# A change to a kernel

A Trainium2 kernel in Tile. Each change is traced through the code before it is run; then its result is given, and at the end why.

## The inputs

From the reference program:

~~~python
D_MODEL = 1024
BATCH = 1
SEQ = 256
DEPTH = 2
DIFF_QK_DIM = 64
DIFF_V_DIM = 2 * DIFF_QK_DIM
N_DIFF_HEADS = (D_MODEL // 2) // DIFF_V_DIM
DIFF_WIDTH = N_DIFF_HEADS * DIFF_V_DIM
SG_GROUP_DIM = 128
N_SG_GROUPS = (D_MODEL // 2) // SG_GROUP_DIM
SG_WIDTH = N_SG_GROUPS * SG_GROUP_DIM
MIX_WIDTH = DIFF_WIDTH + SG_WIDTH
CHUNK = 128
QK_COLS = N_DIFF_HEADS * 2 * DIFF_QK_DIM
IN_COLS = 2 * QK_COLS + DIFF_WIDTH + 2 * SG_WIDTH
ROPE_THETA = 10000.0
Q_BLOCK = 128
N_EXPERT_GROUPS = 4
EXPERTS_PER_GROUP = 8
N_EXPERTS = N_EXPERT_GROUPS * EXPERTS_PER_GROUP
TOP_K_IN_GROUP = 2
D_EXPERT = 512
DEEPNORM_ALPHA = (2.0 * DEPTH) ** 0.25
DEEPNORM_BETA = (8.0 * DEPTH) ** -0.25
LN_EPS = 1e-5
ADA_SCALE = 0.1
kernel_name = "hymba_diffattn_sgmlp_hmoe_deepnorm"
~~~

The reference program's inputs, by name, type and shape:

~~~text
x: float32 [1, 256, 1024]
c: float32 [1, 1024]
w_ada: float32 [2, 1024, 6144]
b_ada: float32 [2, 6144]
w_in: float32 [2, 1024, 2560]
lambda_q1: float32 [2, 64]
lambda_k1: float32 [2, 64]
lambda_q2: float32 [2, 64]
lambda_k2: float32 [2, 64]
subln_g: float32 [2, 128]
sg_ln_g: float32 [2, 4, 128]
sg_ln_b: float32 [2, 4, 128]
w_spatial: float32 [2, 4, 128, 128]
b_spatial: float32 [2, 4, 128]
w_out: float32 [2, 1024, 1024]
ln1_g: float32 [2, 1024]
ln1_b: float32 [2, 1024]
w_group: float32 [2, 1024, 4]
b_group: float32 [2, 4]
w_router: float32 [2, 4, 1024, 8]
b_router: float32 [2, 4, 8]
w_gate: float32 [2, 32, 1024, 512]
w_up: float32 [2, 32, 1024, 512]
w_down: float32 [2, 32, 512, 1024]
ln2_g: float32 [2, 1024]
ln2_b: float32 [2, 1024]
~~~

## The kernel

This version passes the check below. Parts that the changes do not touch are left out, as marked.

~~~python
import math
from contextlib import ExitStack
import concourse.bass as bass
import concourse.tile as tile
from concourse import mybir
from concourse._compat import with_exitstack
F32 = mybir.dt.float32
BF16 = mybir.dt.bfloat16
I32 = mybir.dt.int32
AF = mybir.ActivationFunctionType
ALU = mybir.AluOpType
AX = mybir.AxisListType
PSUM = bass.MemoryType.PSUM
P = 128
# ... lines 15 to 21 left out
def kernel_body(
    ctx: ExitStack,
    tc: tile.TileContext,
    x, c, w_ada, b_ada, w_in, lambda_q1, lambda_k1, lambda_q2, lambda_k2, subln_g,
    sg_ln_g, sg_ln_b, w_spatial, b_spatial, w_out, ln1_g, ln1_b, w_group, b_group,
    w_router, b_router, w_gate, w_up, w_down, ln2_g, ln2_b, rope_cos, rope_sin,
    out,
):
    nc = tc.nc
    V, S, G, T = nc.vector, nc.scalar, nc.gpsimd, nc.tensor
    L = w_in.shape[0]
    D = x.shape[2]
    NT = x.shape[1]
    NTC = NT // P
    KD = D // P
    DE = w_gate.shape[3]
    KF = DE // P
    NE = w_gate.shape[1]
    NG = w_group.shape[2]
    EG = NE // NG
    NQ = NE // 4
    H = 4
    ALPHA = (2.0 * L) ** 0.25
# ... lines 45 to 47 left out
    const = ctx.enter_context(tc.tile_pool(name="const", bufs=1))
    small_pool = ctx.enter_context(tc.tile_pool(name="small", bufs=1))
    TWO = ("mx", "smx", "sgst", "bnst", "mv", "rs", "nm", "attss", "attrs", "adaraw", "cn",
           "rs_vln", "rs_yln", "rs_tln", "rs_vat", "rs_yat", "rs_tat")
    class small:
        @staticmethod
        def tile(shape, dt, tag, name):
            return small_pool.tile(shape, dt, tag=tag, name=name, bufs=2 if tag in TWO else 1)
    rows = ctx.enter_context(tc.tile_pool(name="rows", bufs=1))
    pa = ctx.enter_context(tc.tile_pool(name="pa", bufs=2, space=PSUM))
    py = ctx.enter_context(tc.tile_pool(name="py", bufs=4, space=PSUM))
    pm = ctx.enter_context(tc.tile_pool(name="pm", bufs=2, space=PSUM))
    stream = []
    def add(key, src):
        stream.append((key, src))
    def add_k(keys_srcs, halves=(0, 1)):
# ... lines 64 to 71 stand in the diff
    def add_out(l):
        for hf in (1, 0):
            for h in range(2):
# ... lines 75 to 111 stand in the diff
    held, slot_of, taken = {}, {}, {}
    counts = {}
    pos = {"issued": 0, "done": 0}
    later = []
    def pump(limit=RING):
# ... lines 117 to 123 stand in the diff
                    taken[key[1], e] = nc.values_load(counts[key[1]][0:1, e:e + 1],
                                                      engines=[mybir.EngineType.SP], min_val=0, max_val=NT)
                nc.sync.dma_start(v, src, cond=taken[key[1], e] > 0)
            else:
                nc.sync.dma_start(v, src)
            held[key] = v
            pos["issued"] += 1
# ... lines 131 to 133 left out
    def done(*keys):
        for key in keys:
            held.pop(key)
            free.append(slot_of.pop(key))
            pos["done"] += 1
        pump()
    class Work:
# ... lines 141 to 143 left out
        def tile(self, shape, dt, tag, name, bufs=None):
            return self.pool.tile(shape, dt, tag=tag, name=f"{name}_{self.name}", bufs=bufs or self.sizes.get(tag, 1))
    def front_pool(l):
        return Work(f"front{l}", {"t2": 3, "aT": 2})
# ... lines 148 to 151 left out
    X = const.tile([P, NTC, KD, P], F32, name="X")
    fp = front_pool(0)
    xin = fp.tile([P, NTC, D], F32, tag="hT", name="xin")
    def Xn(tci, half=None):
        v = X[:, tci] if half is None else X[:, tci, :, half * 64:(half + 1) * 64]
        return v.rearrange("t k p -> t p k")
    badac = const.tile([P, L, 6, KD], F32, name="badac")
# ... lines 159 to 161 left out
    for tci in range(NTC):
        nc.sync.dma_start(xin[:, tci, :], x[0, tci * P:(tci + 1) * P, :])
    nc.sync.dma_start(badac, b_ada.rearrange("l (s p k) -> p l s k", s=6, k=KD))
    ident = const.tile([P, P], F32, name="ident")
    G.memset(ident, 0.0)
    G.affine_select(ident, ident, pattern=[[-1, P]], base=0, channel_multiplier=1,
                    compare_op=ALU.not_equal, fill=1.0)
    identb = const.tile([P, P], BF16, name="identb")
    V.tensor_copy(identb, ident)
    maskb = const.tile([P, P], BF16, name="maskb")
    G.memset(maskb, 0.0)
    G.affine_select(maskb, maskb, pattern=[[-1, P]], base=0, channel_multiplier=1,
                    compare_op=ALU.is_ge, fill=-3.0e37)
    onesb = const.tile([P, P], BF16, name="onesb")
    G.memset(onesb, 1.0)
    upper = const.tile([P, P], BF16, name="upper")
    G.memset(upper, 1.0)
    G.affine_select(upper, upper, pattern=[[1, P]], base=0, channel_multiplier=-1,
                    compare_op=ALU.is_gt, fill=0.0)
    iota = const.tile([P, SLOTS], F32, name="iota")
    G.iota(iota, pattern=[[1, SLOTS]], base=-int(OFF), channel_multiplier=0,
           allow_small_or_imprecise_dtypes=True)
    desc = const.tile([P, 8], F32, name="desc")
    G.iota(desc, pattern=[[-1, 8]], base=8, channel_multiplier=0, allow_small_or_imprecise_dtypes=True)
    onec = const.tile([P, 1], F32, name="onec")
# ... lines 187 to 200 left out
        G.affine_select(rws, rws, pattern=[[0, 1]], base=-r, channel_multiplier=1,
                        compare_op=ALU.not_equal, fill=1.0)
    G.affine_select(rws, rws, pattern=[[0, 1]], base=R_ADA - 1, channel_multiplier=-1,
                    compare_op=ALU.is_ge, fill=1.0)
# ... lines 205 to 224 left out
        G.affine_select(wsp, wsp, pattern=[[0, 4], [-1, P]], base=0, channel_multiplier=1,
                        compare_op=ALU.is_ge, fill=0.0)
        ps = pm.tile([P, 4, P], F32, tag="m", name=f"wTps{l}")
# ... lines 228 to 231 left out
    def setup_loads(fp):
# ... lines 233 to 249 left out
        gst = fp.tile([1, 2, 2, L * 64], F32, tag="gr", name="lamst")
# ... lines 251 to 258 left out
        def reorder(l, rg, rr):
            G.tensor_copy(wrs[l][:, :, 0:NG], rg)
            G.tensor_copy(wrs[l][:, :, NG:].rearrange("p k (g e) -> p g k e", g=NG), rr)
        for l in range(L):
            st = fp.tile([P, 3 * P], F32, tag="aT", name=f"rst{l}")
            rg = st[:, 0:KD * NG].rearrange("p (k g) -> p k g", g=NG)
            dma(rg, w_group[l].rearrange("(p k) g -> p k g", k=KD))
            rr = st[:, P:P + KD * NE].rearrange("p (g k e) -> p g k e", g=NG, e=EG)
# ... lines 267 to 269 left out
    def setup_compute():
        lst = stage.pop("lam")
        sm = const.tile([1, 2, L], F32, name="lamsm")
        for i in range(2):
            V.tensor_tensor(lst[i][:, 0, :], lst[i][:, 0, :], lst[i][:, 1, :], op=ALU.mult)
            V.tensor_reduce(sm[:, i, :], lst[i][:, 0, :].rearrange("o (l f) -> o l f", l=L), axis=AX.X, op=ALU.add)
        ex = const.tile([1, 2, L], F32, name="lamex")
        S.activation(ex, sm, AF.Exp)
        lr = const.tile([1, L], F32, name="lamrow")
        V.tensor_tensor(lr, ex[:, 1, :], ex[:, 0, :], op=ALU.subtract)
        for l in range(L):
            V.tensor_scalar_add(lr[:, l:l + 1], lr[:, l:l + 1], -lam_init(l))
        stage["lr"] = lr
    def setup_lambda():
        lr = stage.pop("lr")
        ps = pm.tile([P, 512], F32, tag="m", name="lamps")
        T.matmul(ps[:, 0:L], onec[0:1, :].to_broadcast([1, P]), lr, start=True, stop=True)
        V.tensor_copy(lam, ps[:, 0:L])
    def scale_rows(fp):
        rw = stage["rw"]
        V.tensor_scalar_mul(rw, rw, rws)
        four = fp.tile([NROW, 4, 32], F32, tag="aT", name="four")
        V.tensor_copy(four, ident[0:NROW, 0:32].unsqueeze(1).to_broadcast([NROW, 4, 32]))
        stage["four"] = four
    def split_rows(fp):
        rw, four = stage.pop("rw"), stage.pop("four")
        for c0 in (0, 512):
            sl = slice(c0, c0 + 512)
            ps = pm.tile([P, 512], F32, tag="m", name="rwps")
# ... lines 299 to 301 left out
            r1 = fp.tile([P, 512], F32, tag="t2", name="rwr")
# ... lines 303 to 306 left out
    def spread(ps, r, c0, n, start, stop):
        T.matmul(ps, pick3[:, r:r + 1].to_broadcast([P, ps.shape[0]]), rw3[:, c0:c0 + n], start=start, stop=stop)
    csl = const.tile([P, KD], F32, name="csl")
    S.activation(csl, cT, AF.Silu)
    def cs(k):
        return csl[:, k:k + 1].to_broadcast([P, 32])
    S.preload_act_table_set(LNEXP)
    modc = const.tile([P, L, 4, KD], F32, name="modc")
# ... lines 315 to 332 stand in the diff
        S.copy(r, ps)
        raw = small.tile([P, 2, KD], F32, tag="adaraw", name=f"adaraw{l}_{first}")
        for k0 in (0, 4):
            tp = pm.tile([64, 4, 2, 2, 32], F32, tag="m", name="adaT")
            for k in range(4):
                T.transpose(tp[:, k].rearrange("p w h c -> p (w h c)"), r[:, k0 + k::KD], ident)
            for h in range(2):
# ... lines 340 to 418 stand in the diff
        S.copy(r, ps)
        return r
    def gate_finish(full, r):
        for h in range(2):
            ps2 = pm.tile([P, 512], F32, tag="m", name="gtps")
            T.matmul(ps2, selg[:, h:h + 1].to_broadcast([P, P]), r, start=True, stop=True)
            S.activation(full[:, h * 512:(h + 1) * 512], ps2, AF.Identity, bias=onec)
    def rescale_step(h, r, op):
        ps = pm.tile([P, 512], F32, tag="m", name="rsps")
        spread(ps, r, h * 512, 512, True, True)
        for tci in range(NTC):
            V.tensor_tensor(Xn(tci, h), Xn(tci, h), ps.rearrange("t (p k) -> t p k", k=KD), op=op)
    def rescale(rg, rb):
        for h in range(2):
            rescale_step(h, rg, ALU.mult)
            rescale_step(h, rb, ALU.add)
    def affine_cols(l, sub):
        gc = small.tile([P, KD], F32, tag=f"gc{sub}", name=f"gc{l}_{sub}")
        bc = small.tile([P, KD], F32, tag=f"bc{sub}", name=f"bc{l}_{sub}")
# ... lines 438 to 443 left out
        V.tensor_tensor(bc, b, gc, op=ALU.mult)
        V.tensor_tensor(bc, bc, sh, op=ALU.add)
        V.tensor_tensor(gc, gc, g, op=ALU.mult)
        return gc, bc
    def rstd_of(dst, v, scale, shape, nm, meanwhile=None):
        ve = small.tile(shape, F32, tag="rs_v" + nm, name="rsv")
        V.tensor_scalar(ve, v, scale, EPS, op0=ALU.mult, op1=ALU.add)
        y = small.tile(shape, F32, tag="rs_y" + nm, name="rsy")
        S.activation(y, ve, AF.Ln)
        S.activation(y, y, AF.Exp, scale=-0.5)
        meanwhile = meanwhile or iter(())
        next(meanwhile, None)
        t = small.tile(shape, F32, tag="rs_t" + nm, name="rst")
        if shape[1] == 1:
            V.scalar_tensor_tensor(t, y, ve, y, op0=ALU.mult, op1=ALU.mult)
        else:
            V.tensor_tensor(t, y, y, op=ALU.mult)
            next(meanwhile, None)
            V.tensor_tensor(t, t, ve, op=ALU.mult)
        next(meanwhile, None)
        V.tensor_scalar(t, t, -0.5, 1.5, op0=ALU.mult, op1=ALU.add)
        next(meanwhile, None)
        V.tensor_tensor(dst, y, t, op=ALU.mult)
    def mean_rstd(st):
        mv = small.tile([P, 2], F32, tag="mv", name="mv")
        V.bn_aggr(mv, st)
        rs = small.tile([P, 1], F32, tag="rs", name="rs")
        rstd_of(rs, mv[:, 1:2], 1.0, [P, 1], "ln")
        return mv[:, 0:1], rs
    def normalise(tci):
        st = small.tile([P, 2, 6], F32, tag="bnst", name="bnst")
        flat = X[:, tci].rearrange("t k p -> t (k p)")
        for h in range(2):
            V.bn_stats(st[:, h, :], flat[:, h * 512:(h + 1) * 512])
        mu, rs = mean_rstd(st)
        V.tensor_scalar(flat, flat, mu, rs, op0=ALU.subtract, op1=ALU.mult)
    def normalise_psum(tci, ps, st):
        mu, rs = mean_rstd(st)
        nm = small.tile([P, 1], F32, tag="nm", name="nm")
        V.scalar_tensor_tensor(nm, mu, -1.0, rs, op0=ALU.mult, op1=ALU.mult)
        S.activation(Xn(tci, 1), ps[1].rearrange("t (p k) -> t p k", k=KD), AF.Identity, scale=rs, bias=nm)
        V.tensor_scalar(Xn(tci, 0), ps[0].rearrange("t (p k) -> t p k", k=KD), mu, rs,
                        op0=ALU.subtract, op1=ALU.mult)
    def transpose_X(pool, tag, tci, kk):
        ps = pool.tile([P, 4, P], F32, tag=tag, name="hTps")
        for k in range(4):
            T.transpose(ps[:, k, :], X[:, tci, kk + k, :], ident)
        return ps
    def make_hT(dst_k, gc, bc, tci, early=None):
        for kk in range(0, KD, 4):
            ps = early.pop((tci, kk)) if early else transpose_X(pm, "m", tci, kk)
            for i in range(4):
                k = kk + i
                dst = dst_k(k)[:, tci * P:(tci + 1) * P]
                if kk == 0:
                    V.tensor_scalar(dst, ps[:, i, :], gc[:, k:k + 1], bc[:, k:k + 1], op0=ALU.mult, op1=ALU.add)
                else:
                    S.activation(dst, ps[:, i, :], AF.Identity, scale=gc[:, k:k + 1], bias=bc[:, k:k + 1])
    def mixing(l, fp, y_prev, sts):
        hT = fp.tile([P, KD, NT], F32, tag="hT", name="hT")
        def section(l, s, tci):
            ps = pa.tile([P, 512], F32, tag="a", name=f"sec{l}_{s}_{tci}")
            for k in range(KD):
                T.matmul(ps, hT[:, k, tci * P:(tci + 1) * P], held["in", l, s, k // 4][:, k % 4, :],
                         start=(k == 0), stop=(k == KD - 1))
                if tci == NTC - 1 and k % 4 == 3:
                    done(("in", l, s, k // 4))
# ... lines 511 to 523 stand in the diff
                    gr1 = gate_copy(l, 2, gsum1, fp, "gr")
        if l == 0:
            for tci in range(NTC):
                G.tensor_scalar_mul(X[:, tci], X[:, tci], ALPHA)
        qk = fp.tile([P, 2, H, NT], F32, tag="qk", name="qk")
        rq = {}
        def rope(ps, which, tci):
            pv = ps.rearrange("t (m h f) -> t m h f", h=2, f=32)
            a = fp.tile([P, 8, 2, 32], F32, tag="t2", name="ropea")
            b = fp.tile([P, 8, 2, 32], F32, tag="t2", name="ropeb")
            cb = cos[:, tci, :].unsqueeze(1).to_broadcast([P, 16, 32])
            sb = sin[:, tci, :].unsqueeze(1).to_broadcast([P, 8, 32])
# ... lines 536 to 540 left out
            V.tensor_tensor(a[:, :, 1, :], a[:, :, 1, :], b[:, :, 1, :], op=ALU.add)
            rq[which, tci] = a.rearrange("t m h f -> t (m h f)")
        def qk_T(which, tci):
            a = rq.pop((which, tci))
            ps = pm.tile([P, H, P], F32, tag="m", name="qkTps")
            for h in range(H):
                T.transpose(ps[:, h, :], a[:, h * P:(h + 1) * P], ident)
            S.copy(qk[:, which, :, tci * P:(tci + 1) * P], ps)
# ... lines 549 to 552 left out
        def vs_stats():
            mv = small.tile([P, NTC, 4, 2], F32, tag="sgmv", name="sgmv")
            for tci in range(NTC):
                for g in range(4):
                    st = small.tile([P, 6], F32, tag="sgst", name="sgst")
                    V.bn_stats(st, zv[:, tci, g * P:(g + 1) * P])
                    V.bn_aggr(mv[:, tci, g, :], st)
            rs = small.tile([P, NTC, 4], F32, tag="sgrs", name="sgrs")
# ... lines 561 to 563 left out
        def vs_norm(mv, rs):
# ... lines 565 to 568 left out
            for c0, op in ((0, ALU.mult), (512, ALU.add)):
                ps = pm.tile([P, 512], F32, tag="m", name="sgps")
                spread(ps, R_SG + l, c0, 512, True, True)
# ... lines 572 to 575 left out
        def scores(h):
            s_ps = [py.tile([P, 512], F32, tag="s", name=f"s{h}_{m}") for m in range(2)]
            for qc in range(2):
                c0, c1 = kcols[qc]
# ... lines 580 to 586 left out
            e = fp.tile([P, 2, 3 * P], F32, tag="t2", name=f"e{h}")
            sm = small.tile([P, 2, 2], F32, tag="smx", name="smx")
            for qc in range(2):
                c0, c1 = kcols[qc]
# ... lines 591 to 593 left out
            for qc in range(2):
                c0, c1 = kcols[qc]
# ... lines 596 to 600 left out
            for qc in range(2):
                c0, c1 = kcols[qc]
# ... lines 603 to 607 left out
        def a_T(h):
            e = es.pop(h)
            ps = pm.tile([P, 3, P], F32, tag="m", name="aTps")
            for i in range(3):
                T.transpose(ps[:, i, :], e[:, 0, i * P:(i + 1) * P], ident)
            t = fp.tile([P, 3, P], F32, tag="aT", name=f"aT{h}")
            V.tensor_copy(t, ps)
            aTs[h] = t
        def att(h):
            vh = slice(h * P, (h + 1) * P)
# ... lines 618 to 621 left out
        def att_norm(ov, qc):
            ss = small.tile([P, H], F32, tag="attss", name="attss")
            at = fp.tile([P, H, P], F32, tag="t2", name=f"at{qc}")
            for h in range(H):
                S.activation(at[:, h, :], ov[:, h, :], AF.Square, accum_out=ss[:, h:h + 1])
            rs = small.tile([P, H], F32, tag="attrs", name="attrs")
            rstd_of(rs, ss, 1.0 / P, [P, H], "at")
            V.tensor_tensor(at, ov, rs.unsqueeze(2).to_broadcast([P, H, P]), op=ALU.mult)
            return at
        def att_T(qc, at):
            ps = pm.tile([P, H, P], F32, tag="m", name="attT")
            for h in range(H):
                T.transpose(ps[:, h, :], at[:, h, :], ident)
            V.tensor_scalar(cat[:, :, qc * P:(qc + 1) * P], ps, sublnc[:, l:l + 1], 1.0 - lam_init(l),
                            op0=ALU.mult, op1=ALU.mult)
        def spatial(wT):
            for n in range(NTC):
                ps = py.tile([P, 512], F32, tag="s", name="mix")
# ... lines 640 to 645 left out
        def u_part(g):
            ps = pa.tile([P, 512], F32, tag="a", name=f"u{g}")
            for k in range(KD):
                T.matmul(ps[:, 0:NT], held["in", l, U_, k // 4][:, k % 4, g * P:(g + 1) * P], hT[:, k, :],
                         start=(k == 0), stop=(k == KD - 1))
                if g == 3 and k % 4 == 3:
                    done(("in", l, U_, k // 4))
            S.activation(zu[:, g, :], ps[:, 0:NT], AF.Gelu)
        def rescale_part(i):
            if l == 0:
                return
            h, (r, op) = i // 2, ((R_LN2G, ALU.mult), (R_LN2B, ALU.add))[i % 2]
            ps = pm.tile([P, 512], F32, tag="m", name="rsps")
            spread(ps, r + l - 1, h * 512, 512, True, True)
            row = fp.tile([P, 512], F32, tag="t2", name="rsrow")
# ... lines 661 to 667 stand in the diff
        q1 = section(l, Q_, 1)
        rope(q0, 0, 0)
        qk_T(0, 0)
        rope(q1, 0, 1)
        if l == 0:
            scale_rows(fp)
        k0 = section(l, K_, 0)
        qk_T(0, 1)
        rope(k0, 1, 0)
# ... lines 677 to 679 left out
        fold_on(8)
        if l == 0:
            split_rows(fp)
        vs_part(0)
        qk_T(1, 1)
        vs_part(1)
        fold_on(8)
# ... lines 687 to 693 stand in the diff
        u_part(0)
        wT = spatial_T(l, fp)
        if l == 0:
            setup_compute()
        rescale_part(0)
        u_part(1)
        fold_too(4)
# ... lines 701 to 716 left out
        S.copy(vv[:, 0, :], section(l, V_, 0))
# ... lines 718 to 721 left out
        scores(3)
        S.copy(vv[:, 1, :], section(l, V_, 1))
        fold_too(8)
        ovs = [py.tile([P, 512], F32, tag="s", name=f"att{qc}").rearrange("t (h d) -> t h d", h=H) for qc in range(NTC)]
        cg = fp.tile([P, 2, D], F32, tag="hT", name="cg")
        cat = cg[:, 0, :].rearrange("p (h t) -> p h t", h=H)
        gt1 = cg[:, 1, :]
# ... lines 729 to 735 stand in the diff
        gate_finish(gt1, gr1)
        att(2)
        att(3)
        o_ps = [[], []]
        def wo(tci, h, hf):
            w = held["out", l, h, hf]
            if hf == 1:
                o_ps[tci].append(py.tile([P, 512], F32, tag="s", name=f"wo{tci}{h}"))
            for kk in range(4):
                T.matmul(o_ps[tci][h], (cat, zu)[hf][:, kk, tci * P:(tci + 1) * P], w[:, kk, :],
                         start=(hf == 1 and kk == 0), stop=(hf == 0 and kk == 3))
            if tci == NTC - 1:
                done(("out", l, h, hf))
        ats = [att_norm(ovs[tci], tci) for tci in range(NTC)]
        ovs.clear()
        for tci in range(NTC):
            for h in range(2):
                wo(tci, h, 1)
            att_T(tci, ats[tci])
        ats.clear()
        asum = None
# ... lines 757 to 763 stand in the diff
                residual(tci, h, o_ps[tci][h], gt1, fp)
            normalise(tci)
        return asum
    def residual(tci, h, ps, gt, pool):
        t = pool.tile([P, 512], F32, tag="t2", name="res")
        V.tensor_tensor(t, ps, gt[:, h * 512:(h + 1) * 512], op=ALU.mult)
        xv = Xn(tci, h)
        V.tensor_tensor(xv, xv, t.rearrange("t (p k) -> t p k", k=KD), op=ALU.add)
    def one_hot_max(lg, shape, nm, res):
        red = shape[:-1] + [1]
        n = shape[-1]
        m = small.tile(red, F32, tag="ohm" + nm, name="ohm" + nm)
        oh = small.tile(shape, F32, tag="oh" + nm, name="oh" + nm)
        f = small.tile(red, F32, tag="ohf" + nm, name="ohf" + nm)
        res += [m, oh]
        d = desc[:, 0:n]
        for _ in shape[1:-1]:
            d = d.unsqueeze(1)
        yield V.tensor_reduce(m, lg, axis=AX.X, op=ALU.max)
        yield V.tensor_tensor(oh, lg, m.to_broadcast(shape), op=ALU.is_equal)
        yield V.tensor_tensor(oh, oh, d.to_broadcast(shape), op=ALU.mult)
        yield V.tensor_reduce(f, oh, axis=AX.X, op=ALU.max)
        yield V.tensor_tensor(oh, oh, f.to_broadcast(shape), op=ALU.is_equal)
    def routing(l, wr, asum, fp):
        Xp = fp.tile([P, KD, 3 * NTC * P // 2], F32, tag="Xp", name="Xp")
        parts = Xp.bitcast(BF16).rearrange("t k (a c d) -> t a c k d", a=3, c=NTC)
        rem = []
        lgT = fp.tile([P, NT], F32, tag="sg", name="lgT")
# ... lines 792 to 798 stand in the diff
        G.tensor_tensor(rem[0], X[:, 0], parts[:, 0, 0], op=ALU.subtract)
        S.copy(parts[:, 0, 1], X[:, 1])
        rem.append(fp.tile([P, KD, P], F32, tag="XT", name="rem1"))
        G.tensor_tensor(rem[1], X[:, 1], parts[:, 0, 1], op=ALU.subtract)
        hTs = [fp.tile([P, KD // 2, NT], F32, tag="XT", name=f"hT{i}") for i in range(2)]
        def hk(k):
            return hTs[k // 4][:, k % 4]
        make_hT(hk, gc, bc, 0, early)
        S.copy(parts[:, 1, 0], rem[0])
        G.tensor_tensor(parts[:, 2, 0], rem[0], parts[:, 1, 0], op=ALU.subtract)
        for kk in (0, 4):
            early[1, kk] = transpose_X(py, "s", 1, kk)
        make_hT(hk, gc, bc, 1, early)
        S.copy(parts[:, 1, 1], rem[1])
        G.tensor_tensor(parts[:, 2, 1], rem[1], parts[:, 1, 1], op=ALU.subtract)
        rem.clear()
        NL = NG + NE
        ps = pa.tile([P, 512], F32, tag="a", name="rt")
# ... lines 817 to 820 left out
        V.tensor_copy(lgT[0:NL], ps[0:NL, 0:NT])
        S.copy(lgT[64:64 + NL], ps[64:64 + NL, 0:NT])
        ps2 = pa.tile([P, 512], F32, tag="a", name="rt2")
        lgp = ps2[:, 0:NTC * NL].rearrange("p (c n) -> p c n", c=NTC)
        for tci in range(NTC):
            spread(lgp[:, tci], R_RT, l * NL, NL, True, False)
            T.matmul(lgp[:, tci], lgT[:, tci * P:(tci + 1) * P], fold, start=False, stop=True)
# ... lines 828 to 834 stand in the diff
        le2 = lgbig[:, :, NL:NL + NE].rearrange("p c (g e) -> p c g e", g=NG)
        rg, ra, rb = [], [], []
        both = lgbig[:, :, NL + NE:].rearrange("p c (g e) -> p c g e", g=NG)
        ge = small.tile(sh3, F32, tag="ge", name="ge")
        def experts_of_groups():
            yield from one_hot_max(le, sh4, "a", ra)
            yield V.scalar_tensor_tensor(le2, ra[1], -3.0e38, le, op0=ALU.mult, op1=ALU.add)
            yield from one_hot_max(le2, sh4, "b", rb)
            yield V.tensor_tensor(both, ra[1], rb[1], op=ALU.add)
        def group():
            yield from one_hot_max(gl, sh3, "g", rg)
            yield V.tensor_tensor(ge, gl, rg[0].to_broadcast(sh3), op=ALU.subtract)
        g1 = group()
        for _ in experts_of_groups():
            next(g1, None)
        goh = rg[1]
        S.activation(ge, ge, AF.Exp)
        mk = small.tile(sh4, BF16, tag="mk", name="mk")
        V.tensor_tensor(mk, both, goh.unsqueeze(3).to_broadcast(sh4), op=ALU.mult)
        mkf = mk.rearrange("p c g e -> p c (g e)")
        ps3 = pa.tile([P, 512], F32, tag="a", name="rt3")
        pos_ps = ps3[:, 0:NTC * NE].rearrange("p (c e) -> p c e", e=NE)
# ... lines 857 to 859 left out
        cnt_ps = ps3[:, 128:128 + NE]
        T.matmul(cnt_ps, onesb, mkf[:, 0, :], start=True, stop=False)
        T.matmul(cnt_ps, onesb, mkf[:, 1, :], start=False, stop=True)
        posm = small.tile([P, NTC, NE], F32, tag="posm", name="posm")
        V.scalar_tensor_tensor(posm, mkf, -OFF, pos_ps, op0=ALU.mult, op1=ALU.add)
        def rest(pool):
            dv = small.tile([P, NTC, NG], F32, tag="dv", name="dv")
# ... lines 867 to 869 left out
            gp = small.tile([P, NTC, 1], F32, tag="gp", name="gp")
            V.tensor_reduce(gp, ge, axis=AX.X, op=ALU.add)
            V.reciprocal(gp, gp)
            V.tensor_tensor(goh, goh, gp.to_broadcast(sh3), op=ALU.mult)
            w1 = small.tile(sh3, F32, tag="w1", name="w1")
# ... lines 875 to 878 left out
            comb = small.tile(sh4, F32, tag="comb", name="comb")
            V.tensor_tensor(comb, ra[1], w1.unsqueeze(3).to_broadcast(sh4), op=ALU.mult)
            V.tensor_tensor(rb[1], rb[1], dv.unsqueeze(3).to_broadcast(sh4), op=ALU.mult)
            V.tensor_tensor(comb, comb, rb[1], op=ALU.add)
            combf = comb.rearrange("p c g e -> p c (g e)")
            counts[l] = small.tile([1, NE], I32, tag="cn", name="cn")
            V.tensor_copy(counts[l], cnt_ps[0:1, :])
            ovc = small.tile([P, NTC, NE], F32, tag="ovc", name="ovc")
# ... lines 887 to 895 left out
    def experts(l, gc, bc, Xp, posm, rest, gsum, mp):
# ... lines 897 to 899 left out
            g = mp.tile([P, NTC, 4 * SLOTS], BF16, tag="G", name=f"G{q}")
# ... lines 901 to 913 left out
        def gather(q, js=(0, 1)):
# ... lines 915 to 918 left out
            for kk in range(0, KD, 2):
# ... lines 920 to 925 left out
                for k in (kk, kk + 1):
                    for i, j in enumerate(js):
# ... lines 928 to 931 left out
                        else:
                            S.activation(dst, ps[:, k - kk, i, :], AF.Identity,
                                         scale=gc[:, k:k + 1], bias=bc[:, k:k + 1])
        y = [[py.tile([P, 512], F32, tag="s", name=f"y{tci}{h}") for h in range(2)] for tci in range(NTC)]
        wts, eos = {}, {}
        st = small.tile([P, NTC, 2, 6], F32, tag="bnst2", name="bnst2")
        def proj(i, nm):
            xt = XTs[i]
            ps = pa.tile([P, 512], F32, tag="a", name=f"{nm}{i}")
            for k in range(KD):
                for j in range(2):
                    T.matmul(ps[64 * j:64 * j + 64], xt[:, k, 64 * j:64 * j + 64],
                             held[nm, l, 2 * i + j, k // 4][:, k % 4, :], start=(k == 0), stop=(k == KD - 1))
                if k % 4 == 3:
                    done(*[(nm, l, 2 * i + j, k // 4) for j in range(2)])
            return ps
        def scatter(i, tci, hs=(0, 1)):
            wt, eo = wts[i], eos[i]
            for h in hs:
                T.matmul(y[tci][h], wt[:, tci, :], eo[:, h, :],
                         start=(i == 0), stop=(i == NE // 2 - 1))
        def add_x():
            for tci in range(NTC):
                for h in range(2):
                    T.matmul(y[tci][h], ident, Xn(tci, h), start=False, stop=False)
        def w_T(i):
            w = Ws[i // 2]
            ps = pm.tile([P, NTC, P], F32, tag="m", name="wtps")
            for tci in range(NTC):
                T.transpose(ps[:, tci, :], w[:, tci, (i % 2) * P:(i % 2 + 1) * P], ident)
            t = mp.tile([P, NTC, P], F32, tag="wt", name=f"wt{i}", bufs=1)
            S.copy(t, ps)
            wts[i] = t
        gr = gate_copy(l, 5, gsum, mp)
# ... lines 966 to 968 left out
        gt2 = rows.tile([P, D], F32, tag="row", name=f"gt{l}")
        weights(0)
        for i in range(NE // 2):
            gps = proj(i, "gate")
# ... lines 973 to 976 left out
            last = i == NE // 2 - 1
            if last:
                scatter(i - 1, 0)
                scatter(i - 1, 1)
# ... lines 981 to 983 left out
            V.tensor_tensor(a, sg, ups, op=ALU.mult)
            if i == 0:
                gate_finish(gt2, gr)
                gather(0, (1,))
            if i % 2 == 0 and i // 2 + 1 < NQ:
                selection(i // 2 + 1)
            if 0 < i and not last:
# ... lines 991 to 997 stand in the diff
                if not last:
                    scatter(i - 1, 1)
                wts.pop(i - 1)
                eos.pop(i - 1)
            w_T(i)
            if i % 2 == 1 and i // 2 + 1 < NQ:
# ... lines 1004 to 1026 stand in the diff
                add_x()
                if l + 1 < L:
                    affine[l + 1] = affine_cols(l + 1, 0)
        S.preload_act_table_set(LNEXP)
        for tci in range(NTC):
            scatter(NE // 2 - 1, tci, (1,))
            V.bn_stats(st[:, tci, 1, :], y[tci][1])
        sts = [st[:, tci] for tci in range(NTC)]
        return y, sts, ovc, ci, gt2
    def spill(l, gc, bc, Xp, ovc, ci, gt, y, sts, mp):
        n = nc.values_load(ci[0:1, 0:1], min_val=0, max_val=NT)
        with tc.If(n > SLOTS):
# ... lines 1039 to 1042 left out
            for k in range(KD):
                ps = pa.tile([P, 512], F32, tag="a", name="ovh")
# ... lines 1045 to 1048 left out
                S.activation(Xp[:, k, 0:NT], ps[:, 0:NT], AF.Identity, scale=gc[:, k:k + 1], bias=bc[:, k:k + 1])
            with tc.For_i(0, NE, 1) as e:
                for kk in range(KF):
                    f0 = kk * P
                    wg = mp.tile([P, KD, P], F32, tag="XT", name="ovg", bufs=3)
                    G.dma_start(wg, w_gate[l][bass.ds(e, 1), :, f0:f0 + P].rearrange(
                        "o (p k) f -> p (o k) f", k=KD))
                    wu = mp.tile([P, KD, P], F32, tag="XT", name="ovu", bufs=3)
                    G.dma_start(wu, w_up[l][bass.ds(e, 1), :, f0:f0 + P].rearrange(
                        "o (p k) f -> p (o k) f", k=KD))
                    wd = mp.tile([P, D], F32, tag="eo", name="ovd", bufs=1)
                    G.dma_start(wd, w_down[l][bass.ds(e, 1), f0:f0 + P, :].rearrange("o p f -> p (o f)"))
                    gps = pa.tile([P, 512], F32, tag="a", name="ovgp")
                    ups = pa.tile([P, 512], F32, tag="a", name="ovup")
# ... lines 1063 to 1065 left out
                    aT = mp.tile([P, NT], F32, tag="sg", name="ova", bufs=1)
                    S.activation(aT, gps[:, 0:NT], AF.Silu)
                    V.tensor_tensor(aT, aT, ups[:, 0:NT], op=ALU.mult)
                    for tci in range(NTC):
                        for h in range(2):
                            T.matmul(y[tci][h], aT[:, tci * P:(tci + 1) * P], wd[:, h * 512:(h + 1) * 512],
                                     start=(kk == 0), stop=(kk == KF - 1))
                for tci in range(NTC):
                    for h in range(2):
                        t = mp.tile([P, 512], F32, tag="t2", name="ovt")
# ... lines 1076 to 1078 left out
                        V.tensor_tensor(xv, xv, t.rearrange("t (p k) -> t p k", k=KD), op=ALU.add)
            for tci in range(NTC):
                for h in range(2):
                    T.matmul(y[tci][h], ident, Xn(tci, h), start=True, stop=True)
                    V.bn_stats(sts[tci][:, h, :], y[tci][h])
    y, sts = None, None
    early, affine = {}, {}
    for l in range(L):
        if l == 0:
            copies = setup_loads(fp)
            pump()
            for f in copies:
                f()
# ... lines 1092 to 1098 stand in the diff
            load_spatial(l, fp)
        asum = mixing(l, fp, y, sts)
        fp.stack.close()
        mp = moe_pool(l)
        gc, bc, Xp, posm, rest, gsum = routing(l, wrs[l], asum, mp)
        y, sts, ovc, ci, gt2 = experts(l, gc, bc, Xp, posm, rest, gsum, mp)
        spill(l, gc, bc, Xp, ovc, ci, gt2, y, sts, mp)
        S.preload_act_table_set(LNEXP)
        if l + 1 == L:
            fg = mp.tile([P, D], F32, tag="XT", name="fing", bufs=3)
            fb = []
            for h in range(2):
                ps = pa.tile([P, 512], F32, tag="a", name="fingps")
                spread(ps, R_LN2G + l, h * 512, 512, True, True)
                S.copy(fg[:, h * 512:(h + 1) * 512], ps)
            for h in range(2):
                fb.append(pm.tile([P, 512], F32, tag="m", name="finbps"))
                spread(fb[h], R_LN2B + l, h * 512, 512, True, True)
            mv = small.tile([P, NTC, 2], F32, tag="fmv", name="fmv")
            for tci in range(NTC):
                V.bn_aggr(mv[:, tci, :], sts[tci])
            rs = small.tile([P, NTC], F32, tag="frs", name="frs")
            os = [mp.tile([P, D], F32, tag="XT", name=f"o{tci}", bufs=3) for tci in range(NTC)]
            pieces = [(tci, h, slice(h * 512, (h + 1) * 512)) for tci in range(NTC) for h in range(2)]
            def centre():
                for tci, h, cs in pieces:
                    yield V.scalar_tensor_tensor(os[tci][:, cs], y[tci][h], mv[:, tci, 0:1], fg[:, cs],
# ... lines 1126 to 1128 left out
            for _ in centred:
                pass
            for tci, h, cs in pieces:
                o = os[tci][:, cs]
                V.scalar_tensor_tensor(o, o, rs[:, tci:tci + 1], fb[h], op0=ALU.mult, op1=ALU.add)
                (nc.sync if h else S).dma_start(out[0, tci * P:(tci + 1) * P, cs], o)
        mp.stack.close()
_INS = ['x', 'c', 'w_ada', 'b_ada', 'w_in', 'lambda_q1', 'lambda_k1', 'lambda_q2', 'lambda_k2', 'subln_g',
        'sg_ln_g', 'sg_ln_b', 'w_spatial', 'b_spatial', 'w_out', 'ln1_g', 'ln1_b', 'w_group', 'b_group',
        'w_router', 'b_router', 'w_gate', 'w_up', 'w_down', 'ln2_g', 'ln2_b']
# ... lines 1139 to 1161 left out
    for i, (shape, dtype) in enumerate(_OUTS):
# ... lines 1163 to 1168 left out
~~~

## The check

Each version is built for the chip and then run in the instruction-level simulator with its race detector on. The run must end, and the outputs must be finite and agree with the reference within bounds. A version can fail by a data race, a semaphore race, a deadlock, NaN or inf, wrong values, a read of memory that it has not written, or a refusal by the build. The simulator fills memory that was never written with NaN and refuses most reads of bytes that still belong to an earlier tile. Tile gives a tile its slot at its first write; tiles of one tag take their slots in the order in which the code first writes them, while other ready work may be reordered; a deadlock over slots is found when the kernel is built.

## Change 1, to the kernel above

~~~diff
--- before.py
+++ after.py
@@ -64,8 +64,12 @@
         for hf in halves:
             for key, w in keys_srcs:
                 add(key + (hf,), w.rearrange("(p k) f -> p k f", k=KD)[:, 4 * hf:4 * hf + 4, :])
-    def add_ada(l, qs, halves=(0, 1)):
-        add_k([(("ada", l, q), w_ada[l][:, q * 512:(q + 1) * 512]) for q in qs], halves)
+    ADA_COLS = {"s1": (0, 2048), "g1": (2048, 3072), "s2": (3072, 5120), "g2": (5120, 6144)}
+    def add_ada(l, part, ks):
+        c0, c1 = ADA_COLS[part]
+        n = 2048 // (c1 - c0)
+        for k in ks:
+            add(("ada", l, part, k), w_ada[l].rearrange("(p k) f -> p k f", k=KD)[:, n * k:n * k + n, c0:c1])
     def add_in(l, secs):
         for s in secs:
             add_k([(("in", l, s), w_in[l][:, s * 512:(s + 1) * 512])])
@@ -75,37 +79,39 @@
                 src = (w_out[l][hf * 512:(hf + 1) * 512, h * 512:(h + 1) * 512]
                        .rearrange("(k p) f -> p k f", p=P))
                 add(("out", l, h, hf), src)
+    def down_parts(l, i):
+        if i == NE // 2 - 1:
+            return [((0, 4), (0, 512)), ((0, 2), (512, 1024)), ((2, 4), (512, 1024))]
+        return [((0, 2), (0, 1024)), ((2, 4), (0, 1024))]
     def add_experts(l):
         for e in range(0, NE, 2):
             for nm, w in (("gate", w_gate), ("up", w_up)):
                 add_k([((nm, l, e + j), w[l, e + j]) for j in (0, 1)])
-            for h in range(2):
-                step = 2 if (l, e, h) == (L - 1, NE - 2, 1) else KF
-                for k0 in range(0, KF, step):
-                    for j in (0, 1):
-                        add(("down", l, e + j, h, k0), w_down[l, e + j][:, h * 512:(h + 1) * 512]
-                            .rearrange("(k p) f -> p k f", p=P)[:, k0:k0 + step, :])
+            for part in down_parts(l, e // 2):
+                ks, cs_ = part
+                for j in (0, 1):
+                    add(("down", l, e + j, part), w_down[l, e + j].rearrange("(p k) f -> p k f", k=KF)
+                        [:, ks[0]:ks[1], cs_[0]:cs_[1]])
     Q_, K_, V_, U_, VS_ = 0, 1, 2, 3, 4
     for l in range(L):
         if l == 0:
-            for q in range(4):
-                add_ada(0, [q])
+            add_ada(0, "s1", range(8))
             add_in(l, [Q_])
         if l > 0:
-            add_ada(l, [4, 5])
+            add_ada(l, "g1", range(4))
             add_in(l, [Q_])
         add_in(l, [K_, VS_])
-        add_ada(l, [6, 7, 8, 9], (0,))
+        add_ada(l, "s2", range(4))
         add_in(l, [U_])
         if l + 1 < L:
-            add_ada(l + 1, [0, 1, 2, 3], (0,))
+            add_ada(l + 1, "s1", range(4))
         add_in(l, [V_])
         if l + 1 < L:
-            add_ada(l, [4, 5])
-            add_ada(l + 1, [0, 1, 2, 3], (1,))
+            add_ada(l, "g1", range(4))
+            add_ada(l + 1, "s1", range(4, 8))
         add_out(l)
-        add_ada(l, [6, 7, 8, 9], (1,))
-        add_ada(l, [10, 11])
+        add_ada(l, "s2", range(4, 8))
+        add_ada(l, "g2", range(4))
         add_experts(l)
     slots = [ring.tile([P, 4 * 512], F32, tag=f"w{i}", name=f"w{i}") for i in range(RING)]
     free = list(range(RING))
@@ -117,7 +123,7 @@
         while pos["issued"] < len(stream) and pos["issued"] - pos["done"] < limit:
             key, src = stream[pos["issued"]]
             slot_of[key] = free.pop(0)
-            v = slots[slot_of[key]].rearrange("p (k f) -> p k f", k=4)[:, 0:src.shape[1], :]
+            v = slots[slot_of[key]].rearrange("p (k f) -> p k f", f=src.shape[2])[:, 0:src.shape[1], :]
             e = key[2] if key[0] in ("gate", "up", "down") else -1
             if e >= UNCOND:
                 if (key[1], e) not in taken:
@@ -315,18 +321,20 @@
     def ada_add(l, first, raw):
         src = 0 if first == 0 else 3
         V.tensor_tensor(modc[:, l, first:first + 2, :], raw, badac[:, l, src:src + 2, :], op=ALU.add)
-    def ada_sum(l, base, folded):
-        ps = pa.tile([P, 512], F32, tag="a", name=f"ada{l}_{base}")
-        for j in range(4):
-            T.matmul(ps[32 * j:32 * j + 32], onec.to_broadcast([P, 32]),
-                     held["ada", l, base, 0][:, j, :], start=True, stop=folded == KD)
-        done(("ada", l, base, 0))
+    def ada_sum(l, part, folded, meanwhile=None):
+        ps = pa.tile([P, 512], F32, tag="a", name=f"ada{l}_{part}")
+        if folded:
+            for j in range(4):
+                T.matmul(ps[32 * j:32 * j + 32], onec.to_broadcast([P, 32]),
+                         held["ada", l, part, 0][:, 0, j * 512:(j + 1) * 512], start=True, stop=folded == KD)
+            done(("ada", l, part, 0))
         for k in range(folded, KD):
             for j in range(4):
-                T.matmul(ps[32 * j:32 * j + 32], cs(k), held["ada", l, base + j, k // 4][:, k % 4, :],
-                         start=False, stop=(k == KD - 1))
-            if k % 4 == 3:
-                done(*[("ada", l, base + j, k // 4) for j in range(4)])
+                T.matmul(ps[32 * j:32 * j + 32], cs(k), held["ada", l, part, k][:, 0, j * 512:(j + 1) * 512],
+                         start=(k == 0), stop=(k == KD - 1))
+            done(("ada", l, part, k))
+            if meanwhile:
+                meanwhile(k)
         return ps
     def ada_cols(l, first, ps, pool):
         r = pool.tile([P, 512], F32, tag="t2", name=f"adar{l}_{first}")
@@ -340,79 +348,48 @@
                 V.tensor_copy(raw[64 * h:64 * h + 64, :, k0:k0 + 4].rearrange("p w k -> p k w"),
                               tp[:, :, :, h, 0])
         ada_add(l, first, raw)
-    def ada_fold(l, base):
-        acc = held["ada", l, base, 0]
-        for j in range(4):
-            w = held["ada", l, base + j, 0]
-            for k in range(4):
-                c1 = csl[:, k:k + 1]
+    def ada_fold(l, part):
+        acc = held["ada", l, part, 0][:, 0, :]
+        for k in range(4):
+            w = held["ada", l, part, k][:, 0, :]
+            for j in range(4):
+                c = slice(j * 512, (j + 1) * 512)
                 if k == 0:
-                    yield V.tensor_scalar_mul(acc[:, j, :], w[:, k, :], c1)
+                    yield V.tensor_scalar_mul(acc[:, c], w[:, c], csl[:, k:k + 1])
                 else:
-                    yield V.scalar_tensor_tensor(acc[:, j, :], w[:, k, :], c1, acc[:, j, :],
+                    yield V.scalar_tensor_tensor(acc[:, c], w[:, c], csl[:, k:k + 1], acc[:, c],
                                                  op0=ALU.mult, op1=ALU.add)
-            if j:
-                done(("ada", l, base + j, 0))
-    def ada_fold_too(l, base, halves):
-        acc = held["ada", l, base, 0]
-        for hf in halves:
+            if k:
+                done(("ada", l, part, k))
+    def ada_fold_too(l, part):
+        acc = held["ada", l, part, 0][:, 0, :]
+        for k in range(KD):
+            w = held["ada", l, part, k][:, 0, :]
             for j in range(4):
-                w = held["ada", l, base + j, hf]
-                for k in range(4):
-                    S.activation(w[:, k, :], w[:, k, :], AF.Identity, scale=csl[:, 4 * hf + k:4 * hf + k + 1])
-                    if k < 3:
-                        yield
-                G.tensor_tensor(w[:, 0:2, :], w[:, 0:2, :], w[:, 2:4, :], op=ALU.add)
-                if hf == 0:
-                    G.tensor_tensor(acc[:, j, :], w[:, 0, :], w[:, 1, :], op=ALU.add)
-                else:
-                    G.tensor_tensor(w[:, 0, :], w[:, 0, :], w[:, 1, :], op=ALU.add)
-                    G.tensor_tensor(acc[:, j, :], acc[:, j, :], w[:, 0, :], op=ALU.add)
-                if hf or j:
-                    done(("ada", l, base + j, hf))
-                yield
-    def ada_cols_first(l, first, base, pool, x_in):
-        raw = small.tile([P, 2, KD], F32, tag="adaraw", name=f"adaraw{l}_{first}")
-        for q in range(4):
-            ps = pa.tile([P, 512], F32, tag="a", name=f"ada{l}_{base}_{q}")
-            for hf in range(2):
-                w = held["ada", l, base + q, hf]
-                for j in range(4):
-                    T.matmul(ps[32 * j:32 * j + 32], cs(4 * hf + j), w[:, j, :],
-                             start=(hf == 0), stop=(hf == 1))
-                done(("ada", l, base + q, hf))
-            r = pool.tile([P, 512], F32, tag="t2", name=f"adar{l}_{first}_{q}")
-            S.copy(r, ps)
-            h = q % 2
-            if q == 2:
-                x_in()
-            for k0 in (0, 4):
-                tp = pm.tile([64, 4, 4, 32], F32, tag="m", name="adaT")
-                for k in range(4):
-                    T.transpose(tp[:, k].rearrange("p j c -> p (j c)"), r[:, k0 + k::KD], ident)
-                V.tensor_reduce(raw[64 * h:64 * h + 64, q // 2, k0:k0 + 4], tp[:, :, :, 0], axis=AX.X, op=ALU.add)
-            if q == 2:
-                for tci in range(NTC):
-                    for kk in (0, 4):
-                        early[tci, kk] = transpose_X(py, "s", tci, kk)
-        ada_add(l, first, raw)
-    def gate_sum(l, base, which, ps=None):
+                c = slice(j * 512, (j + 1) * 512)
+                S.activation(w[:, c], w[:, c], AF.Identity, scale=csl[:, k:k + 1])
+                if j < 3:
+                    yield
+            if k:
+                G.tensor_tensor(acc, acc, w, op=ALU.add)
+                done(("ada", l, part, k))
+            yield
+    def gate_sum(l, part, which, ps=None):
         if ps is None:
-            ps = pa.tile([P, 512], F32, tag="a", name=f"gate{l}_{base}")
+            ps = pa.tile([P, 512], F32, tag="a", name=f"gate{l}_{part}")
             for i in range(2):
                 spread(ps[64 * i:64 * i + 32], R_ADA + 2 * l + which // 3, i * 512, 512, True, False)
             ks = range(0, KD // 2, 2)
         else:
             ks = range(KD // 2, KD, 2)
         for k in ks:
+            w = held["ada", l, part, k // 2]
             for i in range(2):
-                w = held["ada", l, base + i, k // 4]
                 for j in range(2):
                     p0 = 64 * i + 32 * j
-                    T.matmul(ps[p0:p0 + 32], cs(k + j), w[:, (k + j) % 4, :],
+                    T.matmul(ps[p0:p0 + 32], cs(k + j), w[:, j, i * 512:(i + 1) * 512],
                              start=(k == 0 and j == 1), stop=(k == KD - 2))
-            if k % 4 == 2:
-                done(*[("ada", l, base + i, k // 4) for i in range(2)])
+            done(("ada", l, part, k // 2))
         return ps
     def gate_copy(l, which, ps, pool, tag="t2"):
         r = pool.tile([P, 512], F32, tag=tag, name=f"gr{l}_{which}")
@@ -511,13 +488,13 @@
             return ps
         gc, bc = affine.pop(l) if l else affine_cols(l, 0)
         if l > 0:
-            gsum1 = gate_sum(l, 4, 2)
+            gsum1 = gate_sum(l, "g1", 2)
             normalise_psum(0, y_prev[0], sts[0])
         for tci in range(NTC):
             make_hT(lambda k: hT[:, k], gc, bc, tci, early)
             if tci == 0:
                 if l > 0:
-                    gate_sum(l, 4, 2, gsum1)
+                    gate_sum(l, "g1", 2, gsum1)
                     normalise_psum(1, y_prev[1], sts[1])
                 q0 = section(l, Q_, 0)
                 if l > 0:
@@ -661,7 +638,7 @@
             S.copy(row, ps)
             for tci in range(NTC):
                 G.tensor_tensor(Xn(tci, h), Xn(tci, h), row.rearrange("t (p k) -> t p k", k=KD), op=op)
-        folds = ada_fold(l, 6)
+        folds = ada_fold(l, "s2")
         def fold_on(n):
             for _ in range(n):
                 next(folds, None)
@@ -687,7 +664,7 @@
         S.preload_act_table_set(LNEXP)
         mv, rs = vs_stats()
         zu = fp.tile([P, 4, NT], F32, tag="zu", name="zu")
-        folds_too = ada_fold_too(l + 1, 0, (0, 1)) if l + 1 < L else iter(())
+        folds_too = ada_fold_too(l + 1, "s1") if l + 1 < L else iter(())
         def fold_too(n):
             for _ in range(n):
                 next(folds_too, None)
@@ -729,7 +706,7 @@
         att(0)
         att(1)
         if l + 1 < L:
-            gr1 = gate_copy(l, 2, gate_sum(l, 4, 2, gate_sum(l, 4, 2)), fp, "gr")
+            gr1 = gate_copy(l, 2, gate_sum(l, "g1", 2, gate_sum(l, "g1", 2)), fp, "gr")
             fold_too(32)
         a_T(2)
         a_T(3)
@@ -757,7 +734,7 @@
         for tci in range(NTC):
             for h in range(2):
                 if tci == 0 and h == 0 and l + 1 < L:
-                    asum = ada_sum(l + 1, 0, 8)
+                    asum = ada_sum(l + 1, "s1", 8)
                 elif tci == 0 and h == 1 and l + 1 < L:
                     ada_cols(l + 1, 0, asum, fp)
                 wo(tci, h, 0)
@@ -792,7 +769,7 @@
         G.memset(lgT, 0.0)
         for kk in (0, 4):
             early[0, kk] = transpose_X(py, "s", 0, kk)
-        ada_cols(l, 2, ada_sum(l, 6, KD // 2), fp)
+        ada_cols(l, 2, ada_sum(l, "s2", KD // 2), fp)
         gc, bc = affine_cols(l, 1)
         S.copy(parts[:, 0, 0], X[:, 0])
         rem.append(fp.tile([P, KD, P], F32, tag="eo", name="rem0"))
@@ -828,7 +805,7 @@
         lgbig = fp.tile([P, NTC, NL + 2 * NE], F32, tag="wt", name="lgbig")
         lg = lgbig[:, :, 0:NL]
         V.tensor_copy(lg, lgp)
-        gsum = gate_sum(l, 10, 5, gate_sum(l, 10, 5))
+        gsum = gate_sum(l, "g2", 5, gate_sum(l, "g2", 5))
         gl = lg[:, :, 0:NG]
         sh3, sh4 = [P, NTC, NG], [P, NTC, NG, EG]
         le = lg[:, :, NG:].rearrange("p c (g e) -> p c g e", g=NG)
@@ -991,7 +968,7 @@
                 scatter(i - 1, 0)
             ps = pm.tile([P, KF, P], F32, tag="m", name="atps")
             for kk in range(KF):
-                T.transpose(ps[:, kk, :], a[:, kk * P:(kk + 1) * P], ident)
+                T.transpose(ps[:, kk, :], a[:, kk::KF], ident)
             aT = mp.tile([P, KF, P], F32, tag="aT", name=f"eaT{i}", bufs=1)
             V.tensor_copy(aT, ps)
             if i > 0:
@@ -1004,23 +981,25 @@
                 weights(i // 2 + 1)
             eo = mp.tile([P, 2, 512], F32, tag="eo", name=f"eo{i}", bufs=1)
             eos[i] = eo
-            for h in range(2):
-                ps = pm.tile([P, 512], F32, tag="m", name="dps")
-                step = held["down", l, 2 * i, h, 0].shape[1]
-                for kk in range(KF):
-                    k0 = kk - kk % step
-                    for j in range(2):
-                        T.matmul(ps[64 * j:64 * j + 64], aT[:, kk, 64 * j:64 * j + 64],
-                                 held["down", l, 2 * i + j, h, k0][:, kk - k0, :],
-                                 start=(kk == 0), stop=(kk == KF - 1))
-                    if last and h == 1 and kk == 1:
-                        for tci in range(NTC):
-                            scatter(i, tci, (0,))
-                        for tci in range(NTC):
-                            V.bn_stats(st[:, tci, 0, :], y[tci][0])
-                    if (kk + 1) % step == 0:
-                        done(*[("down", l, 2 * i + j, h, k0) for j in range(2)])
-                V.tensor_tensor(eo[:, h, :], ps, gt2[:, h * 512:(h + 1) * 512], op=ALU.mult)
+            dps = [pm.tile([P, 512], F32, tag="m", name="dps") for h in range(2)]
+            for part in down_parts(l, i):
+                ks, cs_ = part
+                for kk in range(*ks):
+                    for h in range(cs_[0] // 512, cs_[1] // 512):
+                        c0 = h * 512 - cs_[0]
+                        for j in range(2):
+                            T.matmul(dps[h][64 * j:64 * j + 64], aT[:, kk, 64 * j:64 * j + 64],
+                                     held["down", l, 2 * i + j, part][:, kk - ks[0], c0:c0 + 512],
+                                     start=(kk == 0), stop=(kk == KF - 1))
+                done(*[("down", l, 2 * i + j, part) for j in range(2)])
+                for h in range(cs_[0] // 512, cs_[1] // 512):
+                    if ks[1] == KF:
+                        V.tensor_tensor(eo[:, h, :], dps[h], gt2[:, h * 512:(h + 1) * 512], op=ALU.mult)
+                if last and part == ((0, 2), (512, 1024)):
+                    for tci in range(NTC):
+                        scatter(i, tci, (0,))
+                    for tci in range(NTC):
+                        V.bn_stats(st[:, tci, 0, :], y[tci][0])
             if i == NE // 2 - 3:
                 rescale(R_LN1G + l, R_LN1B + l)
             if i == NE // 2 - 2:
@@ -1092,7 +1071,14 @@
             def x_in():
                 for tci in range(NTC):
                     (V.tensor_copy if tci else S.copy)(X[:, tci], xin[:, tci].rearrange("t (p k) -> t k p", k=KD))
-            ada_cols_first(0, 0, 0, fp, x_in)
+            def first_X(k):
+                if k == 3:
+                    x_in()
+                elif k == 5:
+                    for tci in range(NTC):
+                        for kk in (0, 4):
+                            early[tci, kk] = transpose_X(py, "s", tci, kk)
+            ada_cols(0, 0, ada_sum(0, "s1", 0, first_X), fp)
             del xin
         else:
             fp = front_pool(l)
~~~

### Trace

1. The hunks in order.
 - `add_ada`: keys become `("ada", l, part, k)`; sources become row slices of w_ada 2048 or 1024 columns wide.
 - `down_parts`/`add_experts`: w_down is loaded as `(p k) f` in parts.
 - Stream order: part names replace column blocks.
 - `pump`: the slot view takes `f=src.shape[2]`.
 - `ada_sum`: optional fold and a `meanwhile` callback; one `pa` bank.
 - `ada_fold`, `ada_fold_too`: accumulate over k into entry 0's slot.
 - `ada_cols_first` goes; `gate_sum` is reindexed.
 - Call sites in mixing and routing are renamed.
 - Experts: strided transpose of `a`, and two `pm` banks `dps` live together.
 - Layer 0: `first_X` runs inside `ada_sum`.

2. Slot views. A slot is `[P, 4 * 512]`, 2048 floats.
 - s1 and s2: n = 2048//2048 = 1, source [128,1,2048], view k=1.
 - g1 and g2: n = 2, source [128,2,1024], view k=2; key k=3 takes rows 6:8 of 8.
 - "in", "gate", "up", "out": [128,4,512], as before.
 - down: [128,2,1024] normally; on the last pair [128,4,512], then [128,2,512] within a k=4 view.
 
 All fit. The column limits equal the old block numbers times 512: 4→2048, 6→3072, 10→5120.

3. Ring accounting. Could a `held[...]` lookup come before its DMA is issued, or the ring fill up? Entries per group, old and new: first s1 8 and 8; g1 4 and 4; each half of s2 4 and 4; each half of the next s1 4 and 4; g2 4 and 4; down 4 and 4, on the last pair 6 and 6. The groups keep their positions. RING is on a left-out line, but with equal counts the lead depends only on `done` order. In layer 0 `ada_sum` releases one entry per k in stream order k=0..7. `gate_sum` first trip uses keys 0 and 1, its second 2 and 3, also in order. Down parts are consumed in the order in which they are added, j inside. In `pump`, `e = key[2]` still gives the expert for down, and "ada" still gives -1. The number of releases within the layer before `rest` sets `counts[l]` is unchanged.

4. `ada_sum` in its three uses.
 - folded=0: the `if folded` block is skipped; `start=(k == 0)` opens and k=7 stops, four quadrants at 32j.
 - folded=4: the onesum matmul has start=True and stop False, then k=4..7 run with start False and stop at 7.
 - folded=8: stop True at once and the loop is empty.
 
 Do four open groups in one bank clear one another? The Trainium skill's PSUM page says a first matmul clears the bank only in the quadrants that it writes, and quadrants 0, 32, 64 and 96 are distinct. Each output is 32×512, one bank.

5. Layer 0 values. Row k of the `(p k)` view pairs with `cs(k)`, which reads `csl[:, k]`. Quadrant j holds columns j*512 onward of 2048: j = 2w+h, and column f = 8p'+k. `ada_cols` transposes `r[:, k0 + k::KD]`, 64 columns, into `p w h c`, and copies to `raw[64 * h:64 * h + 64, :, k0:k0 + 4]`. That matches badac's `(s p k)`. The old quadrants held partial sums and needed the reduction; the new ones hold full sums, so c=0 suffices.

6. `first_X`. At k=3 `x_in` writes both halves of X; at k=5 four `transpose_X` tiles take the four `py` banks. `early` is bound before the layer loop. The X writes precede the transposes in the trace, so Tile records the dependency. The open `pa` group is in another bank. `del xin` follows the only call.

7. `ada_fold`. k=0, j=0..3: `acc[:, c]` = w × csl in place, since w is acc there. k=1..3: acc += w × csl column k, then `done`. This gives 16 yields as before, with the same late release after the last one. Entry 0 remains held until `ada_sum` with folded=4. Four rows folded plus k=4..7 make eight.

8. `ada_fold_too`. Each k scales four 512-wide pieces on ScalarE; k=0 scales acc itself. For k≥1 GpSimd adds w into acc, 2048 fp32 in SBUF, legal there, and releases w. Yields: 3 inside plus 1 at the end, times 8 = 32, as before. Could GpSimd read stale acc from its previous add? The GPSIMD page warns only about partitions that another core wrote; both adds use the same partitions, and Tile tracks the tensor. The slot's next DMA comes after these readers in the trace, so the write-after-read is recorded.

9. `gate_sum`. k=0: w is key 0, row j is global row k+j, paired with `cs(k + j)`; columns i*512. The p0=64i quadrant was opened by `spread`, and p0=64i+32 starts at j=1. k=6 uses key 3, rows 6 and 7, and stops. No row is repeated or missed.

10. Expert down. `a[:, kk::KF]` takes columns 4p+kk for p=0..127; `(p k) f` puts w_down row 4p+kk at partition p, index kk. The contraction agrees. The left-out allocation of `a` is not needed: it was sliced to 512 columns before. Spill loads w_down by itself with contiguous f0 in gate, up and down.

11. `dps`. Do two simultaneous `pm` tiles starve with bufs=2? The pm order is atps, wtps, dps0, dps1. atps is freed by `V.tensor_copy(aT, ps)`, wtps by `S.copy(t, ps)`; that copy needs the one `wt` slot, freed by scatter(i-1), which stands earlier on the PE queue. Neither waits for dps. No pm tile is created between the first dps matmul and the eo writes. Might the names `ps` and `dps`, still bound, hold slots? In mixing `q0`, `q1` and `k0` are all bound while `pa` has two buffers, so a binding does not pin a slot; the release hangs on the accessors. The next atps waits only for the eo multiplication.

12. Accumulation into dps. Middle pair: part 1 runs kk=0,1 for both h, start at kk=0; part 2 runs kk=2,3, stop at 3, then both eo halves. Last pair: part 1 finishes h=0 with kk=0..3 and writes `eo[:, 0]`; part 2 does h=1, kk=0,1, c0=512-512=0, then the h=0 scatter and statistics; part 3 finishes h=1. The halves lie in different banks, and j=0,1 in different quadrant pairs. `wts[i]` is set by `w_T(i)` beforehand.

13. Conditional down loads. A skipped load leaves old slot bytes; could they be NaN? Earlier entries of the ring, of full 2048 floats, have filled the slots, and the short parts are the last in the stream of a layer, fewer bytes than already written. The contents stay finite.

14. Forecast. No step ended in a fault. The riskiest new access is the pair of `dps` banks in the two-buffer `pm` pool, closed by `V.tensor_copy(aT, ps)` and `S.copy(t, ps)`, neither of which depends on dps. The row reordering is closed by `a[:, kk::KF]` matching `(p k) f`. The version should pass; what remains is left-out lines and slot order.

Verdict before the run: it passes the check (chance of passing: 88 in 100).

### Result

The version passed the check. It also gave the right result on a Trainium2 chip.

## Why change 1 passed

A near version read memory that it had not written, or went out of bounds:

~~~text
RuntimeError: Attempt to read data for sbuf tensor bnst2_1202 (id: 163) accessed memory that's partially uninitialized
~~~

From that version to this one:

~~~diff
--- before.py
+++ after.py
@@ -81,5 +81,5 @@
                 add(("out", l, h, hf), src)
     def down_parts(l, i):
-        if (l, i) == (L - 1, NE // 2 - 1):
+        if i == NE // 2 - 1:
             return [((0, 4), (0, 512)), ((0, 2), (512, 1024)), ((2, 4), (512, 1024))]
         return [((0, 2), (0, 1024)), ((2, 4), (0, 1024))]
~~~

The easiest break lies between `down_parts` and the test `if last and part == ((0, 2), (512, 1024)):`. Under that test stand `scatter(i, tci, (0,))` and `V.bn_stats(st[:, tci, 0, :], y[tci][0])`. After the loop only half 1 is scattered and measured.

`last` is true in every layer. The line `if i == NE // 2 - 1:` therefore gives the three-part split in every layer, so the matching part always comes round and half 0 of `bnst2` is written.

The near version asked for `(l, i) == (L - 1, NE // 2 - 1)`. With L = 2, layer 0's last pair got `((0, 2), (0, 1024))` and `((2, 4), (0, 1024))`. The test never matched, half 0 stayed unwritten, and half 1 was written. That is the "partially uninitialized" `bnst2` of the message. The reader is likely `V.bn_aggr(mv, st)` in layer 1, by way of `normalise_psum`. Half 0 of y would also have lacked the last pair's scatter (not run past the error).

The old code keyed the early statistics to `h == 1 and kk == 1`, which every layer reached whatever the split, so its own `L - 1` condition was harmless. The rule comes from the code and the message: a read like this one needs every byte that it covers written.

The trace in hindsight. The forecast was right. Step 12 decides: it places "the h=0 scatter and statistics" after part 2 of the last pair, which is where half 0 of `bnst2` is written. It does not ask whether that part exists in both layers, and step 14 names the `dps` banks as the riskiest access instead.

Step 3 is false in "on the last pair 6 and 6". The old `step` was 2 only for `(L - 1, NE - 2, 1)`, so layer 0's last pair had 4 entries before and has 6 now.

Step 11's order "atps, wtps, dps0, dps1" passes over `weights` and `gather`, whose bodies are partly left out. Its "The next atps waits only for the eo multiplication" is false at `i == NE // 2 - 3`: there `rescale` first-writes four `rsps` tiles of the same `pm` tag between the dps banks and the next atps. They too are read by work that does not depend on atps, so the conclusion stands. The result settles the doubts over `pm` slots and over finite contents under skipped loads, for the check's inputs.

To carry over. When a change makes an action inside a loop depend on one particular element of a generated list, check that the generator yields that element in every case in which the action is needed, here in every layer and not only the last.
